# A change to a kernel

A Trainium2 kernel in Tile. Each change is traced through the code before it is run; then its result is given, and at the end why.

## The inputs

From the reference program:

~~~python
D_MODEL = 1024
BATCH = 1
SEQ = 256
DEPTH = 2
N_EVEN = (DEPTH + 1) // 2
N_ODD = DEPTH // 2
EPS = 1e-6
LRU_WIDTH = D_MODEL // 2
LRU_BLOCKS = 8
LRU_BLOCK = LRU_WIDTH // LRU_BLOCKS
CONV_W = 4
LRU_C = 8.0
FOX_HEADS = 8
FOX_HEAD_DIM = (D_MODEL // 2) // FOX_HEADS
FOX_WIDTH = FOX_HEADS * FOX_HEAD_DIM
Q_BLOCK = 128
EVEN_SPLITS = [LRU_WIDTH, 2 * LRU_WIDTH, 2 * LRU_WIDTH + FOX_WIDTH, 2 * LRU_WIDTH + 2 * FOX_WIDTH, 2 * LRU_WIDTH + 3 * FOX_WIDTH]
EVEN_IN = 2 * LRU_WIDTH + 3 * FOX_WIDTH + FOX_HEADS
GLA_HEADS = 4
GLA_DK = (D_MODEL // 2) // GLA_HEADS
GLA_DV = D_MODEL // GLA_HEADS
GLA_RANK = 16
GLA_TAU = 16.0
GLA_CHUNK = 64
GLA_KW = GLA_HEADS * GLA_DK
GLA_VW = GLA_HEADS * GLA_DV
ODD_SPLITS = [GLA_KW, 2 * GLA_KW, 2 * GLA_KW + GLA_VW, 2 * GLA_KW + 2 * GLA_VW]
ODD_IN = 2 * GLA_KW + 2 * GLA_VW + GLA_RANK
D_FF = 2816
N_EXPERTS = 8
TOP_K = 2
D_FF_EXPERT = 3584
kernel_name = "hybrid_rglru_fox_gla_moe"
~~~

The reference program's inputs, by name, type and shape:

~~~text
x: float32 [1, 256, 1024]
norm_mix: float32 [2, 1024]
norm_ffn: float32 [2, 1024]
norm_final: float32 [1024]
ev_w_in: float32 [1, 1024, 2568]
ev_conv_w: float32 [1, 4, 512]
ev_conv_b: float32 [1, 512]
ev_ga_w: float32 [1, 8, 64, 64]
ev_ga_b: float32 [1, 512]
ev_gx_w: float32 [1, 8, 64, 64]
ev_gx_b: float32 [1, 512]
ev_lambda: float32 [1, 512]
ev_f_b: float32 [1, 8]
ev_w_out: float32 [1, 1024, 1024]
ev_ffn_w1: float32 [1, 1024, 2816]
ev_ffn_w3: float32 [1, 1024, 2816]
ev_ffn_w2: float32 [1, 2816, 1024]
od_w_in: float32 [1, 1024, 3088]
od_gate_w2: float32 [1, 16, 512]
od_gate_b: float32 [1, 512]
od_head_norm: float32 [1, 1024]
od_w_out: float32 [1, 1024, 1024]
od_router: float32 [1, 1024, 8]
od_exp_w1: float32 [1, 8, 1024, 3584]
od_exp_w3: float32 [1, 8, 1024, 3584]
od_exp_w2: float32 [1, 8, 3584, 1024]
~~~

## The kernel

This version passes the check below. Parts that the changes do not touch are left out, as marked.

~~~python
from contextlib import ExitStack, contextmanager
import concourse.bass as bass
import concourse.tile as tile
from concourse import mybir
F32 = mybir.dt.float32
F32R = mybir.dt.float32r
BF16 = mybir.dt.bfloat16
U32 = mybir.dt.uint32
I32 = mybir.dt.int32
AF = mybir.ActivationFunctionType
ALU = mybir.AluOpType
AX = mybir.AxisListType
P = 128
T = 256
NB = T // P
D = 1024
KD = D // P
# ... lines 18 to 23 left out
E8 = 8
FE = 3584
NC_E = FE // 512
HALF = E8 // 2
STEPS = [(e + s, c) for e in range(HALF) for c in range(NC_E) for s in (0, HALF)]
RAW = 3
FINE = 4
WARM = 4, 2
CUTS = 2
RAW_ORDER = "raw", "x0", "x1", "raw", "raw"
TOK_SUBS = 2
# ... lines 35 to 42 left out
def _build(ctx, tc, nc, a, out, dump, stop):
    V, S, G, PE, SP = nc.vector, nc.scalar, nc.gpsimd, nc.tensor, nc.sync
# ... lines 45 to 47 left out
    const = ctx.enter_context(pool("const"))
# ... lines 49 to 51 left out
    wsp = ctx.enter_context(pool("wsp", 1, "right"))
    spare = pool("wspare", 1, "right")
    wsq = ctx.enter_context(spare)
# ... lines 55 to 74 left out
    def load(src, name, cuts=1, between=None):
# ... lines 76 to 79 left out
        t = wraw[tag != "raw"].tile([P, 4096], F32, tag=tag, name=name)
# ... lines 81 to 88 left out
    def loose(ins):
        return ins
    def half_steps(raw, name, n=2, cuts=1):
        r, steps = [], []
        for i in range(n):
            q = slot[0] % slot[1]
            hl = (wsp, wsq)[q == 3].tile([P, 2, 2048], F32R, tag=f"w{q}", name=f"{name}s{i}")
            slot[0] += 1
            h, l = hl[:, 0, :], hl[:, 1, :]
            part = raw[:, i * 2048:(i + 1) * 2048]
# ... lines 99 to 104 left out
    def halves(raw, name, n=2, cuts=1, each=loose):
# ... lines 106 to 109 left out
    def split(dh, dl, src, each=loose, copy=S.copy):
        h = each(copy(dh, src))
        each(V.tensor_sub(dl, src, dh.bitcast(F32)))
        return h
    def mm3(ps, st, mv, first, last, each=None):
# ... lines 115 to 122 left out
    gnp = ctx.enter_context(pool("gnp"))
    def gain(i, q=S):
        g = gnp.tile([P, D], F32, tag="gn", name=f"gn{i}")
        q.dma_start(g, a["gn"][i:i + 1, :].to_broadcast([P, D]))
        return g
    g0 = gnp.tile([1, D], F32, tag="gn", name="gn0")
# ... lines 129 to 133 left out
    ident = cm[:, CM_ID:CM_ID + P]
    onesb = const.tile([P, P], BF16, name="onesb")
    tw = const.tile([P, 2, 64], F32, tag="tw", name="tw")
    triub = tw[:, 0].bitcast(BF16)
    wr = tw[:, 1].rearrange("p (k e) -> p k e", k=KD)
    mh = const.tile([P, 1], F32, name="mh")
    V.memset(mh, -0.5)
    def rstd_of(ss, n, name, scale, r=None, each=loose):
        v = sm.tile([P, n], F32, tag="rv", name=f"{name}v")
        each(V.tensor_scalar(v, ss, scale, EPS, op0=ALU.mult, op1=ALU.add))
# ... lines 144 to 148 left out
    def norm_stat(x, name, each=loose):
        xn = nrm.tile([P, D], F32, tag="xn", name=f"{name}n")
        ss = sm.tile([P, 1], F32, tag="ss", name=f"{name}s")
        each(S.activation(xn, x, AF.Square, accum_out=ss))
        return xn, rstd_of(ss, 1, name, 1.0 / D, None, each)
    def norm_half(xn, x, r, g, half, each=loose):
# ... lines 155 to 158 left out
        V.scalar_tensor_tensor(xn, x, r, g, op0=ALU.mult, op1=ALU.mult)
# ... lines 160 to 171 left out
    def proj_S(ws, xT, evac, name, mid=None, each=None):
        for hf in range(2):
            H, L = ws[hf]
            H = H.rearrange("p (k c) -> p k c", k=KD)
            L = L.rearrange("p (k c) -> p k c", k=KD)
# ... lines 177 to 185 left out
    def proj_M(ws, xT, evac, name):
        for b in range(NB):
            c = slice(b * P, (b + 1) * P)
            for i, w in enumerate(ws):
                ps = pj(f"{name}{b}{i}")
                for k in range(KD):
                    H, L = (t.rearrange("p (k c) -> p k c", c=512)[:, k % 4, :] for t in w[k // 4])
                    mm3(ps, (xT[0][:, k, c], xT[1][:, k, c]), (H, L), k == 0, k == KD - 1)
                evac(b, i, ps)
    def proj_K(w, yT, k0, name):
        for b in range(NB):
            c = slice(b * P, (b + 1) * P)
            for half in range(2):
                ps = pj(f"{name}{b}{half}")
                for k in range(4):
                    H, L = (t.rearrange("p (k c) -> p k c", c=D)[:, k % 2, half * 512:half * 512 + 512] for t in w[k // 2])
# ... lines 202 to 206 left out
    def log1p_exp_neg_abs(o, z, e, u, each=loose):
        each(S.activation(e, z, AF.Abs))
        each(S.activation(e, e, AF.Exp, scale=-1.0))
        V.tensor_scalar(u, e, 1.0, None, op0=ALU.add)
        V.scalar_tensor_tensor(e, u, 1.0, e, op0=ALU.subtract, op1=ALU.subtract)
        each(S.activation(o, u, AF.Ln))
        each(S.activation(u, o, AF.Exp, scale=-1.0))
# ... lines 214 to 217 left out
    with banks(a=2, b=2, c=2):
# ... lines 219 to 233 left out
        pin = tc.keep_in_program_order
# ... lines 235 to 247 left out
        with pool("ev") as ev:
# ... lines 249 to 254 left out
            NR = 80
# ... lines 256 to 280 left out
            part = ev.tile([NR, T], BF16, name="part")
# ... lines 282 to 335 left out
            st = ev.tile([P, 4, 3 + T], F32, tag="xr", name="st")[:, :, :T]
# ... lines 337 to 359 left out
            hl = qv
# ... lines 361 to 388 left out
            def turned(b, hp, p):
# ... lines 390 to 406 left out
            def out_part(w, yT, b, half, ps, ks):
                c = slice(b * P, (b + 1) * P)
                for k in ks:
                    H, L = (t.rearrange("p (k c) -> p k c", c=D)[:, k % 2, half * 512:half * 512 + 512] for t in w[k // 2])
                    mm3(ps, (yT[0][:, k, c], yT[1][:, k, c]), (H, L), k == 0, k == 3, pin)
            todo = [(b, hp) for b in range(NB) for hp in range(4)]
# ... lines 413 to 415 left out
            f130, more = half_steps(load(a["ffn13"][0], "f130"), "f130", cuts=2)
# ... lines 417 to 479 left out
    with banks(a=2, b=4):
        gains = gains1
        xT = fT
        with pool("fn", 2) as fn:
            acc = {(b, half): pb(f"fy{b}{half}") for b in range(NB) for half in range(2)}
            def down(s, hid, w2, b, halfs=range(2), each=None):
                H, L = (t.rearrange("p (k c) -> p k c", c=D) for t in w2)
# ... lines 487 to 491 left out
            def up_tok(s, w, hid, b, mid=None):
                c = slice(b * P, b * P + P)
                ps = pa(f"pu{s}{b}")
                for hf in range(2):
                    H, L = (t.rearrange("p (k c) -> p k c", k=KD) for t in w[hf])
# ... lines 497 to 510 left out
            def new_hid(s):
                return tuple(fn.tile([P, 2, T], F32R, tag=f"h{i}", name=f"hid{i}{s}", bufs=3) for i in range(2))
            ws, hids, w2s = {}, {}, {}
            def get_w(s, each=loose):
                ws[s] = f130 if s == 0 else halves(load(a["ffn13"][s], f"f13{s}"), f"f13{s}", each=each)
                hids[s] = new_hid(s)
            def get_w2(s):
                n = min(2, NSUB - s)
                for i, w in enumerate(halves(load(a["ffn2"][s // 2][:, :n * 2048], f"f2{s}"), f"f2{s}", n)):
# ... lines 520 to 523 left out
            split(*steps[0], pin)
            xn, r = norm_stat(res[:, 1, :], "n11", pin)
            pin(V.scalar_tensor_tensor(xn, res[:, 1, :], r, gains, op0=ALU.mult, op1=ALU.mult))
            split(*steps[1], pin)
            rests = [up_tok(0, ws[0], hids[0], 0)]
            def turn():
                rests.pop(0)()
            rests.append(up_tok(1, ws[1], hids[1], 0, lambda: to_T(xn, xT, 1, "n11", each=pin)))
            for s in range(2):
                rests.append(up_tok(s, ws[s], hids[s], 1, turn))
            turn()
            todo = list(range(TOK_SUBS))
            for s in range(TOK_SUBS, NSUB):
                get_w(s)
                hs = fn.tile([P, 2, T], F32, tag="hs", name=f"hs{s}")
                def up(hf, ps, hs=hs, hid=hids[s]):
                    if hf == 0:
                        S.activation(hs, ps, AF.Silu)
                    else:
                        V.tensor_mul(hs, hs, ps)
                        split(hid[0], hid[1], hs)
                proj_S(ws[s], xT, up, f"pf{s}", turn if rests else None)
                while todo and todo[0] < NSUB - LAST_SUBS and (len(todo) > 1 or s > TOK_SUBS):
                    d = todo.pop(0)
# ... lines 548 to 553 left out
                todo.append(s)
            for d in todo:
# ... lines 556 to 562 left out
            for b in range(NB):
                for i, d in enumerate(todo):
                    for half in range(2):
                        down(d, hids[d], w2s[d], b, (half,), pin)
                        if d == todo[-1]:
                            pin(resid(b, half, acc[b, half]))
                    if not b and i == 0:
                        split(*o_steps[0], pin)
                    if b and i == 0:
                        pin(V.scalar_tensor_tensor(xn, res[:, 0, :], r, gains2, op0=ALU.mult, op1=ALU.mult))
                        split(*o_steps[1], pin)
                    if b and i == 1:
                        to_T(xn, oT, 0, "n20", each=pin)
                        pin(S.copy(o_steps[2][0], o_steps[2][2]))
# ... lines 577 to 582 left out
    pin = tc.keep_in_program_order
    xT = oT
    def high(step):
        pin(S.copy(step[0], step[2]))
    def low(step):
        pin(V.tensor_sub(step[1], step[2], step[0].bitcast(F32)))
    def mov(w, b, ps, ks=range(KD)):
        c = slice(b * P, (b + 1) * P)
        for k in ks:
            H, L = (t.rearrange("p (k c) -> p k c", c=512)[:, k % 4, :] for t in w[k // 4])
            mm3(ps, (xT[0][:, k, c], xT[1][:, k, c]), (H, L), k == 0, k == KD - 1, pin)
    with pool("od") as od:
# ... lines 595 to 606 left out
        junk = od.tile([P, T], BF16, name="gjunk")
# ... lines 608 to 619 left out
        def value(b, i, ps):
            return pin(S.copy(v[:, b, i * 512:i * 512 + 512], ps))
        low(o_steps[2])
        ps = pj("pov00")
        mov(ov0, 0, ps)
        pin(V.scalar_tensor_tensor(xn, res[:, 1, :], r, gains2, op0=ALU.mult, op1=ALU.mult))
        split(*o_steps[3], pin)
        split(wls[0], wls[1], wl, pin)
        value(0, 0, ps)
        ps = pj("pov01")
# ... lines 630 to 632 left out
        last = value(0, 1, ps)
        with tc.issue_after(last.ins):
# ... lines 635 to 639 left out
        ps = pj("pov10")
# ... lines 641 to 648 left out
        for hp in range(2):
            pz = pb(f"pz{hp}")
            for s in range(2):
                h = 2 * hp + s
                pin(PE.matmul(pz[:, s * T:(s + 1) * T], gw2[:, h * P:(h + 1) * P], lr, start=True, stop=True))
# ... lines 654 to 658 left out
        pin(S.activation(t1, t1, AF.Exp, scale=-1.0))
        pin(V.tensor_scalar(t2, t1, 1.0, None, op0=ALU.add))
        pin(V.scalar_tensor_tensor(t1, t2, 1.0, t1, op0=ALU.subtract, op1=ALU.subtract))
        value(1, 0, ps)
        split(*steps[1], pin)
        pin(S.activation(bc, t2, AF.Ln))
        pin(S.activation(t2, bc, AF.Exp, scale=-1.0))
        ps = pj("pov11")
# ... lines 667 to 669 left out
        split(*q_steps[0], pin)
        pin(V.scalar_tensor_tensor(z, z, 0.0, bc, op0=ALU.min, op1=ALU.subtract))
        for h in range(GH):
            pin(V.tensor_tensor_scan(bc[:, h, :], keep, z[:, h, :], 0.0, op0=ALU.mult, op1=ALU.add))
# ... lines 674 to 681 left out
        pin(S.activation(eb, bc, AF.Exp, scale=tau))
        pin(S.activation(en, bc, AF.Exp, scale=-tau))
        pin(S.activation(el, z, AF.Exp, scale=tau))
        low(q_steps[1])
        def swish(b, half, ps):
            c = slice(half * 512, half * 512 + 512)
            pin(S.activation(sg[:, b, c], ps, AF.Silu))
# ... lines 689 to 697 left out
        def put_q(hf, ps):
            o = slice(2 * hf, 2 * hf + 2)
            pin(V.scalar_tensor_tensor(qd[:, o, :], ps, float(P) ** -0.5, eb[:, o, :], op0=ALU.mult, op1=ALU.mult))
            if hf == 0:
                for step in k_steps:
                    split(*step, pin)
            split(*g_steps[hf], pin)
        def put_k(hf, ps):
            o = slice(2 * hf, 2 * hf + 2)
            pin(V.tensor_mul(ki[:, o, :], en[:, o, :], ps))
            pin(V.tensor_mul(ks[:, o, :], el[:, o, :], ps))
            split(*o0_steps[hf], pin)
# ... lines 710 to 713 left out
        def inner(b):
            ps = pt_(f"pks{b}")
            c = slice(b * P, b * P + P)
            for h in range(GH):
                pin(PE.transpose(ps[:, h * P:(h + 1) * P], ks[:, h, c], ident))
            pin(S.copy(kst[:, b], ps.rearrange("p (h c) -> p h c", h=GH)))
            ps = pt_(f"psc{b}")
            for h in range(GH):
                pin(PE.matmul(ps[:, h * P:(h + 1) * P], ki[:, h, c], qd[:, h, c], start=True, stop=True))
            pin(V.copy_predicated(sT[:, b], gmask.unsqueeze(1).to_broadcast([P, GH, P]),
                                  ps.rearrange("p (h c) -> p h c", h=GH)))
        st = [t4("st0", "bc"), t4("st1", "el"), t4("st2")]
        def states(n):
            r, b = slice(GC * (n % 2), GC * (n % 2) + GC), n // 2
            for h in range(GH):
                ps = (pb, pt_)[h % 2](f"pst{h}{n}")
                pin(PE.matmul(ps[:, :T], kst[r, b, h, :], v[r, b, h * T:(h + 1) * T], start=True, stop=True))
                if n == 0:
                    pin(S.copy(st[0][:, h, :], ps[:, :T]))
                else:
                    pin(V.scalar_tensor_tensor(st[n][:, h, :], st[n - 1][:, h, :], eb[:, h, n * GC + GC - 1:n * GC + GC],
                                               ps[:, :T], op0=ALU.mult, op1=ALU.add))
        yT = pairT(act, "gT", "xT")
        def heads(b):
            pss = []
            for hp in range(2):
                ps = pj(f"pgo{b}{hp}")
                pss.append(ps)
                for s in range(2):
# ... lines 743 to 745 left out
                    if b:
                        pin(PE.matmul(q, sT[:, b, h, :], vh, start=True, stop=False))
                    for i in range(2):
                        n = 2 * b + i
                        c = slice(GC * i, GC * i + GC)
                        if not b:
                            pin(PE.matmul(q[c, :], sT[:, b, h, c], vh, start=True, stop=n == 0))
                        if n:
                            pin(PE.matmul(q[c, :], qd[:, h, n * GC:n * GC + GC], st[n - 1][:, h, :], start=False, stop=True))
                for s in range(2):
                    pin(S.activation(junk, ps[:, s * T:(s + 1) * T], AF.Square, accum_out=gss[:, b, 2 * hp + s:2 * hp + s + 1]))
            return pss
        def head_norm(b, pss, r):
            o = sg[:, b, :]
            for h in range(GH):
                c = slice(h * T, h * T + T)
                pin(V.scalar_tensor_tensor(o[:, c], pss[h // 2][:, (h % 2) * T:(h % 2) * T + T], r[:, h:h + 1],
                                           o[:, c], op0=ALU.mult, op1=ALU.mult))
# ... lines 764 to 766 left out
        pin(V.tensor_mul(wr, wr, pc[:, PC_G3:PC_G3 + KD].unsqueeze(2).to_broadcast([P, KD, E8])))
# ... lines 768 to 795 left out
        def out_part(i, w, b, half, ks=range(4)):
            if (b, half) not in acc:
                acc[b, half] = pj(f"poo{b}{half}")
            c = slice(b * P, b * P + P)
            for k in ks:
                H, L = (t.rearrange("p (k c) -> p k c", c=D)[:, k % 2, half * 512:half * 512 + 512] for t in w[k // 2])
                mm3(acc[b, half], (yT[0][:, 4 * i + k, c], yT[1][:, 4 * i + k, c]), (H, L),
                    i == 0 and k == 0, i == 1 and k == 3, pin)
        for half in range(2):
            out_part(0, oo0, 0, half)
        to_T(sg[:, 1, :], yT, 1, "go1", each=pin)
    gains = gain(3)
    mo = ctx.enter_context(pool("mo"))
    xs = mo.tile([P, NB, D], F32, name="xs")
    gates = mo.tile([P, NB, E8], F32, name="gates")
    pos = mo.tile([P, NB, E8], F32, name="pos")
    cnt = mo.tile([1, E8 + 1], I32, name="cnt")
    iota = cm[:, CM_IOTA:CM_IOTA + P]
    iota8 = cm[:, CM_I8:CM_I8 + 8]
    sel = mo.tile([P, NB, E8], BF16, name="sel")
    mx = mo.tile([P, NB, 8], F32, name="mx8")
    oh = mo.tile([P, NB, 2, E8], F32, name="oh8")
# ... lines 818 to 824 stand in the diff
    def onehots(e, off, name, pp=None, blocks=range(NB), each=loose, twice=False):
        if pp is None:
            pp = home(e).tile([P, NB, P], F32, tag="pp", name=f"{name}pp")
        for b in blocks:
            if off:
                each(V.tensor_scalar(pp[:, b, :], iota, float(off), pos[:, b, e:e + 1], op0=ALU.add, op1=ALU.is_equal))
            elif twice:
                each(V.tensor_scalar(pp[:, b, 0:64], iota[:, 0:64], pos[:, b, e:e + 1], None, op0=ALU.is_equal))
                each(V.tensor_scalar(pp[:, b, 64:], iota[:, 64:], back[:, e:e + 1], pos[:, b, e:e + 1],
                                     op0=ALU.add, op1=ALU.is_equal))
            else:
                each(V.tensor_scalar(pp[:, b, :], iota, pos[:, b, e:e + 1], None, op0=ALU.is_equal))
        return pp
    def slots(pp, e, name, each=loose):
        pt = home(e).tile([P, T], F32R, tag="pt", name=f"{name}pt")
        ps = pt_(f"{name}p")
        for b in range(NB):
            each(PE.transpose(ps[:, b * P:(b + 1) * P], pp[:, b, :], ident))
        for b in range(NB):
            each(PE.matmul(ps[:, T:T + E8], pp[:, b, :], gates[:, b, :], start=b == 0, stop=b == NB - 1))
        each(S.copy(pt, ps[:, :T]))
        gs = sm.tile([P, 1], F32, tag=f"gs{e // HALF}", name=f"{name}s")
        each(V.tensor_copy(gs, ps[:, T + e:T + e + 1]))
        return gs, pt
    def gather(pp, blocks, pss):
        for b in blocks:
            for j in range(KD // 4):
                for q in range(4):
# ... lines 853 to 863 stand in the diff
        def out_done(b, half):
            c = slice(half * 512, half * 512 + 512)
            pin(resid(b, half, acc[b, half]))
            pin(S.activation(ex.tile([P, 512], BF16, tag="pt", name=f"n3j{b}{half}"), res[:, b, c], AF.Square,
                             accum_out=s3[:, b, half:half + 1]))
        def out_gain(b, half):
            c = slice(half * 512, half * 512 + 512)
            pin(V.tensor_mul(xs[:, b, c], res[:, b, c], gains[:, c]))
        def out_scale(b):
            ss = sm.tile([P, 1], F32, tag="ss", name=f"n3s{b}")
            pin(V.tensor_add(ss, s3[:, b, 0:1], s3[:, b, 1:2]))
            rstd_of(ss, 1, f"n3{b}", 1.0 / D, rs3[:, b:b + 1])
            return pin(S.activation(xs[:, b, :], xs[:, b, :], AF.Copy, scale=rs3[:, b:b + 1]))
        def route_T(b, j):
            ps = pt_(f"n3t{b}{j}")
            for q in range(4):
                k = 4 * j + q
                pin(PE.transpose(ps[:, q * P:(q + 1) * P], res[:, b, k * P:(k + 1) * P], ident))
            mT[b, j] = (nrm if j else ex).tile([P, 4, P], F32, tag="xn" if j else "hid", name=f"mT{b}{j}")
            pin(S.copy(mT[b, j], ps.rearrange("p (q t) -> p q t", q=4)))
        def logits(b, j):
            if j == 0:
                plg[b] = pb(f"plg{b}")
            for k in range(4 * j, 4 * j + 4):
                pin(PE.matmul(plg[b][:, :E8], mT[b, j][:, k % 4, :], wr[:, k, :], start=k == 0, stop=k == KD - 1))
        def top2(b):
            lg = plg[b][:, :E8]
# ... lines 891 to 893 left out
            pin(V.tensor_tensor(oh[:, b], iota8.unsqueeze(1).to_broadcast([P, 2, E8]),
                                mi[:, 0:2].unsqueeze(2).to_broadcast([P, 2, E8]), op=ALU.is_equal))
            pin(V.tensor_add(sel[:, b, :], oh[:, b, 0, :], oh[:, b, 1, :]))
        def count(b):
            ps = pb(f"pcs{b}")
            if b:
                pin(PE.matmul(ps[:, :E8], onesb, sel[:, 0, :], start=True, stop=False))
            pin(PE.matmul(ps[:, :E8], triub, sel[:, b, :], start=b == 0, stop=True))
            pin(V.tensor_mul(pos[:, b, :], ps[:, :E8], sel[:, b, :]))
            return onehots(0, 0, "oh0", pp, (b,), pin)
        def fill(n):
            for _ in range(n):
                pin(next(g0))
# ... lines 907 to 909 left out
        m000, steps = half_steps(load(a["moe"][0, 0, 0], "m000"), "m000", cuts=2)
        first = [m000]
        for half in range(2):
# ... lines 913 to 915 left out
        for half in range(2):
# ... lines 917 to 924 left out
        for half in range(2):
# ... lines 926 to 935 left out
        pss = [pj(f"ga0{j}") for j in range(2)]
        g0 = gather(pp, range(NB), pss)
        count(0)
# ... lines 939 to 942 left out
        fill(2)
        route_T(1, 1)
        out_gain(1, 1)
        logits(1, 0)
        fill(2)
        logits(1, 1)
        scaled = out_scale(1)
        low(steps[2])
        top2(1)
        fill(4)
        count(1)
        low(steps[3])
# ... lines 955 to 961 stand in the diff
    if stop == 3:
        return done()
    wraw.append(ctx.enter_context(pool("wrawx", 1, "right")))
    wraw[1].tile([P, 4096], F32, tag="x0", name="x0")
# ... lines 966 to 972 stand in the diff
            pin(PE.matmul(ps[:, :E8], onesb, sel[:, b, :], start=b == 0, stop=b == NB - 1))
        return ps
    def route_rest(ps):
        cf = sm.tile([1, E8 + 1], F32, tag="cf", name="cf")
# ... lines 977 to 992 stand in the diff
            pin(V.tensor_scalar(w[:, 0:2], mx[:, b, 0:2], mx[:, b, 0:1], rs3[:, b:b + 1], op0=ALU.subtract, op1=ALU.mult))
            pin(S.activation(w[:, 0:2], w[:, 0:2], AF.Exp, accum_out=w[:, 2:3]))
            pin(V.reciprocal(w[:, 3:4], w[:, 2:3]))
            pin(V.tensor_scalar(w[:, 0:2], w[:, 0:2], w[:, 3:4], None, op0=ALU.mult))
            pin(V.tensor_scalar(gates[:, b, :], oh[:, b, 0, :], w[:, 0:1], None, op0=ALU.mult))
            pin(V.scalar_tensor_tensor(gates[:, b, :], oh[:, b, 1, :], w[:, 1:2], gates[:, b, :], op0=ALU.mult,
                                       op1=ALU.add))
        dump("gates", gates)
    def gated(gs, py, half, name, each=loose):
        y2 = (more if half else nrm).tile([P, 2, 512], F32R, tag="xn", name=f"{name}y{half}")
        yh, yl = y2[:, 0, :], y2[:, 1, :]
        each(S.activation(yh, py[half], AF.Copy, scale=gs))
        each(V.scalar_tensor_tensor(yl, py[half], gs, yh.bitcast(F32), op0=ALU.mult, op1=ALU.subtract))
        return yh, yl
    def scatter(pt, y2, half, name, each=loose):
        pss = [pt_(f"{name}{b}{half}") for b in range(NB)]
        for b in range(NB):
            for i in range(2):
                each(PE.matmul(pss[b], pt[:, b * P:(b + 1) * P], y2[i], start=i == 0, stop=i == 1))
        return lambda: [each(resid(b, half, pss[b])) for b in range(NB)]
    def combine(gs, pt, py, name):
        for half in range(2):
            scatter(pt, gated(gs, py, half, name), half, name)()
    def hidden_T(hs, name, each):
        ps = pt_(f"{name}t")
# ... lines 1018 to 1056 stand in the diff
            each(S.activation(hid, res[:, b, c], AF.Square, accum_out=fs[b][:, half:half + 1]))
            if not half:
                G.tensor_tensor(fins[1][:, b, :], res[:, b, c], fins[0][:, c], op=ALU.mult)
    def final_out():
        each = pin
        y = gnp.tile([P, NB, 512], F32, tag="gn", name="y")
        rs = []
        for b in range(NB):
            ss = sm.tile([P, 1], F32, tag="ss", name=f"nf{b}")
            each(V.tensor_add(ss, fs[b][:, 0:1], fs[b][:, 1:2]))
            rs.append(rstd_of(ss, 1, f"nf{b}", 1.0 / D))
        for b in range(NB):
            rg = fins[1]
            S.activation(rg[:, b, :], rg[:, b, :], AF.Copy, scale=rs[b])
            each(V.scalar_tensor_tensor(y[:, b, :], res[:, b, 512:], rs[b], fins[0][:, 512:], op0=ALU.mult, op1=ALU.mult))
            SP.dma_start(out[b * P:(b + 1) * P, 0:512], rg[:, b, :])
            SP.dma_start(out[b * P:(b + 1) * P, 512:], y[:, b, :])
    N = len(STEPS)
    order = []
    for n in range(N + 1):
        if n < N:
            order += [(n, r) for r in range(4)]
        if n:
            order += [(n, r) for r in (4, 5)]
    after, then = {}, {}
    def at(where, n, r, f, first=False):
        if n == 0:
            r = min(r, 3)
        if n == N and r < 4:
            n, r = N - 1, 5
        k = where.setdefault((n, r), [])
        k.insert(0 if first else len(k), f)
    def weights(i):
        n, r = order[i]
        e, c = STEPS[n if r < 4 else n - 1]
        half = r % 2
        cuts = CUTS if n >= N - FINE else 1
        if not half:
            raws[0] = load(a["moe"][e, c, r // 2], f"m{r // 2}{e}{c}", cuts)
        q = slot[0] % slot[1]
# ... lines 1097 to 1115 stand in the diff
            pin(V.tensor_mul(hid, hid, phs[n][1]))
# ... lines 1117 to 1139 stand in the diff
            def gates_of():
                pts[e] = slots(pps[e], e, f"sl{e}", pin)
            at(then, n, 0, hots)
            at(after, n, 5, gates_of)
        if c == NC_E - 1:
            def add(half):
                adds[e, half]()
            def weighted(half):
                y2s[e, half] = gated(pts[e][0], py, half, f"cb{e}", pin)
            def spread(half):
                adds[e, half] = scatter(pts[e][1], y2s[e, half], half, f"cb{e}", pin)
            if n < N - 1:
                at(then, n + 1, 4, lambda: weighted(0))
                at(after, n + 1, 5, lambda: spread(0))
                at(then, n + 1, 5, lambda: add(0))
                at(then, n + 1, 5, lambda: weighted(1))
                w = (n + 2, 3) if n + 2 < N else (N, 4)
                at(after, *w, lambda: spread(1))
                at(then, *w, lambda: add(1))
            else:
                def fin_load():
                    fs[:] = [sm.tile([P, 2], F32, tag="fs", name=f"fs{b}") for b in range(NB)]
                    fin = act.tile([P, 2, D], F32, tag="xTh", name="fin")
                    fins[:] = fin[:, 0, :], fin[:, 1, :].rearrange("p (b c) -> p b c", b=NB)
                    S.dma_start(fins[0], a["gn"][4:5, :].to_broadcast([P, D]))
                at(then, n, 0, fin_load)
                at(then, n + 1, 4, lambda: weighted(0))
                at(then, n + 1, 5, lambda: add(0))
                at(then, n + 1, 5, lambda: weighted(1))
                at(then, n + 1, 5, lambda: final_part(0, pin))
                at(then, n + 1, 5, lambda: spread(1))
                at(then, n + 1, 5, lambda: add(1))
                middle[:] = [lambda: spread(0)]
    def tokens(e, n0, r0, rs):
        def hots():
            pps[e] = onehots(e, 0, f"oh{e}", each=pin)
        def take(j):
            if not j:
                xes[e] = expert_in(e)
            pss[j] = pt_(f"ga{e}{j}")
            for b in range(NB):
                for q in range(4):
                    k = slice((4 * j + q) * P, (4 * j + q) * P + P)
                    pin(PE.matmul(pss[j][:, q * P:(q + 1) * P], xs[:, b, k], pps[e][:, b, :],
                                  start=b == 0 and q == 0, stop=b == NB - 1 and q == 3))
# ... lines 1185 to 1191 stand in the diff
        if n == 0:
            tokens(HALF, 0, 0, ((0, 1), (0, 2)))
            at(then, 0, 1, route_gates)
        elif c == NC_E - 1 and HALF <= e < E8 - 1:
# ... lines 1196 to 1225 stand in the diff
    final_out()
    over = nc.values_load(cnt[0:1, E8:E8 + 1], min_val=0, max_val=T)
    with tc.If(over > P):
        for e in range(E8):
            pp = onehots(e, P, f"voh{e}")
            g = slots(pp, e, f"vsl{e}")
            xy = act.tile([P, 2, D], F32, tag="xTl", name=f"vx{e}")
            xg = xy[:, 0, :].rearrange("p (k s) -> p k s", k=KD)
            pss = [pa(f"vga{e}{j}") for j in range(2)]
            for _ in gather(pp, range(NB), pss):
                pass
            for j in range(2):
                V.tensor_copy(xg[:, 4 * j:4 * j + 4, :], pss[j].rearrange("p (q s) -> p q s", q=4))
            ya = xy[:, 1, :]
            V.memset(ya, 0.0)
            with tc.For_i(0, NC_E, 1) as c:
                ph = []
                for i in range(2):
                    w = load(a["moe"][e, bass.ds(c, 1), i][0], f"vm{i}{e}").rearrange("p (k c) -> p k c", c=512)
                    ps = pa(f"vph{i}{e}")
                    for k in range(KD):
                        PE.matmul(ps, xg[:, k, :], w[:, k, :], start=k == 0, stop=k == KD - 1)
                    ph.append(ps)
                hs = hid
                S.activation(hs, ph[0], AF.Silu)
                V.tensor_mul(hs, hs, ph[1])
                pt4 = pb(f"vt{e}")
                for q in range(4):
                    PE.transpose(pt4[:, q * P:(q + 1) * P], hs[:, q * P:(q + 1) * P], ident)
                hT = gnp.tile([P, 512], F32, tag="gn", name=f"vhT{e}")
                V.tensor_copy(hT, pt4)
                w = load(a["moe"][e, bass.ds(c, 1), 2][0], f"vm2{e}").rearrange("p (h k c) -> p h k c", h=2, k=4)
                for half in range(2):
                    o = slice(half * 512, half * 512 + 512)
                    ps = pb(f"vpy{e}{half}")
                    for k in range(4):
                        PE.matmul(ps, hT[:, k * P:(k + 1) * P], w[:, half, k, :], start=k == 0, stop=k == 3)
                    V.tensor_add(ya[:, o], ya[:, o], ps)
            combine(*g, [ya[:, 0:512], ya[:, 512:]], f"vcb{e}")
        for half in range(2):
# ... lines 1266 to 1279 left out
def pack(x, norm_mix, norm_ffn, norm_final, ev_w_in, ev_conv_w, ev_conv_b, ev_ga_w, ev_ga_b, ev_gx_w, ev_gx_b,
# ... lines 1281 to 1286 left out
    xr, yr, q, k, v, fl = (w[:, s] for s in (slice(0, 512), slice(512, 1024), slice(1024, 1536), slice(1536, 2048),
                                             slice(2048, 2560), slice(2560, 2568)))
# ... lines 1289 to 1291 left out
    for i, g in enumerate((ev_ga_w[0], ev_gx_w[0])):
        for n in range(8):
            s = slice(64 * (n % 2), 64 * (n % 2) + 64)
# ... lines 1295 to 1299 left out
    for at, vec in ((PC_CONVB, ev_conv_b), (PC_GAB, ev_ga_b), (PC_GXB, ev_gx_b), (PC_LAM, ev_lambda),
                    (PC_GATEB, od_gate_b)):
        pc[:, at:at + 4] = _cols(vec[0])
# ... lines 1303 to 1310 left out
    r["gn"] = np.stack([norm_mix[0], norm_ffn[0], norm_mix[1], norm_ffn[1], norm_final, od_head_norm[0]])
# ... lines 1312 to 1331 left out
    r["odr"] = np.ascontiguousarray(od_router[0].reshape(KD, P, E8).transpose(1, 0, 2))
    moe = np.empty((E8, NC_E, 3, P, 4096), f)
    for i, w in enumerate((od_exp_w1[0], od_exp_w3[0])):
        moe[:, :, i].reshape(E8, NC_E, P, KD, 512)[:] = w.reshape(E8, KD, P, NC_E, 512).transpose(0, 3, 2, 1, 4)
    moe[:, :, 2].reshape(E8, NC_E, P, 2, 4, 512)[:] = od_exp_w2[0].reshape(E8, NC_E, 4, P, 2, 512).transpose(0, 1, 3, 4, 2, 5)
    r["moe"] = moe
    return r
def kernel(**inputs):
# ... lines 1340 to 1344 left out
    for name, v in pack(**{k: np.asarray(v) for k, v in inputs.items()}).items():
        v = np.ascontiguousarray(v)
        arrays["in_" + name] = v
        aps[name] = nc.dram_tensor("in_" + name, v.shape, mybir.dt.from_np(v.dtype), kind="ExternalInput").ap()
    out = nc.dram_tensor("out_0", (1, T, D), F32, kind="ExternalOutput").ap()
# ... lines 1350 to 1353 left out
~~~

## The check

Each version is built for the chip and then run in the instruction-level simulator with its race detector on. The run must end, and the outputs must be finite and agree with the reference within bounds. A version can fail by a data race, a semaphore race, a deadlock, NaN or inf, wrong values, a read of memory that it has not written, or a refusal by the build. The simulator fills memory that was never written with NaN and refuses most reads of bytes that still belong to an earlier tile. Tile gives a tile its slot at its first write; tiles of one tag take their slots in the order in which the code first writes them, while other ready work may be reordered; a deadlock over slots is found when the kernel is built.

## Change 1, to the kernel above

~~~diff
--- before.py
+++ after.py
@@ -818,7 +818,6 @@
     rs3 = mo.tile([P, NB], F32, name="rs3")
     ex = ctx.enter_context(pool("ex"))
     flags = {}
-    few = mo.tile([P, E8], F32, name="few")
     back = mo.tile([P, E8], F32, name="back")
     def home(e):
         return ex if e < HALF else more
@@ -853,11 +852,11 @@
                     c = slice((4 * j + q) * P, (4 * j + q) * P + P)
                     yield PE.matmul(pss[j][:, q * P:(q + 1) * P], xs[:, b, c], pp[:, b, :],
                                     start=b == 0 and q == 0, stop=b == NB - 1 and q == 3)
-    def gathered(j, ps, xe, each=loose):
-        k = slice(4 * j, 4 * j + 4)
-        return split(xe[:, k, :, 0], xe[:, k, :, 1], ps.rearrange("p (q s) -> p q s", q=4), each)
     def expert_in(e):
-        return act.tile([P, KD, P, 2], F32R, tag=("xTh", "xTl")[e // HALF], name=f"xe{e}")
+        return (act.tile([P, KD, 2, P], F32R, tag=("xTh", "xTl")[e // HALF], name=f"xe{e}"),
+                more.tile([P, KD, 64], F32, tag=f"xf{e // HALF}", name=f"xf{e}") if either(e) else None)
+    def either(e):
+        return e > 0
     if True:
         mT = {}
         s3 = sm.tile([P, NB, 2], F32, tag="w2", name="s3")
@@ -955,7 +954,8 @@
         xe = expert_in(0)
         for j in range(2):
             fill(4)
-            gathered(j, pss[j], xe, pin)
+            k = slice(4 * j, 4 * j + 4)
+            split(xe[0][:, k, 0], xe[0][:, k, 1], pss[j].rearrange("p (q s) -> p q s", q=4), pin)
         xes = {0: xe}
         dump("h3", res); dump("pos", pos)
     stage.__exit__(None, None, None)
@@ -966,7 +966,27 @@
     more = ctx.enter_context(pool("more", 1, "right"))
     ctx.enter_context(banks(b=4, a=2))
     hid = ex.tile([P, 512], F32, tag="hid", name="hid")
-    moved = []
+    junk = mo.tile([P, 2], F32, name="junk")
+    kinds = {S: mybir.EngineType.Activation, V: mybir.EngineType.DVE, PE: mybir.EngineType.PE}
+    def one_of(e, q, many, few):
+        if not either(e):
+            return many()
+        with tc.issue_after(next(i for i in reversed(nc.cur_bb.bb.instructions) if i.engine == kinds[q])):
+            with tc.If(flags[e][q] > 64) as cmp:
+                many()
+            with cmp.Else():
+                few()
+    def nothing(q, n=1):
+        for _ in range(n):
+            if q is S:
+                pin(S.copy(junk[:, 0:1], mh))
+            else:
+                pin(V.memset(junk[:, 1:2], 0.0))
+    def pair(e, dh, dl, src, raw, part, at=(slice(None),)):
+        one_of(e, S, lambda: [pin(S.copy(dh[:, c], src[:, c])) for c in at],
+               lambda: pin(S.copy(raw, part)) if raw is not None else nothing(S, len(at)))
+        one_of(e, V, lambda: [pin(V.tensor_sub(dl[:, c], src[:, c], dh[:, c].bitcast(F32))) for c in at],
+               lambda: nothing(V, len(at)))
     def route_counts():
         ps = pt_("pcnt")
         for b in range(NB):
@@ -977,16 +997,14 @@
         pin(V.tensor_copy(cf[:, :E8], ps[0:1, :E8]))
         pin(V.tensor_reduce(cf[:, E8:], cf[:, :E8], axis=AX.X, op=ALU.max))
         pin(V.tensor_copy(cnt, cf))
-        pin(V.tensor_scalar(few, ps[:, :E8], 64.5, None, op0=ALU.is_lt))
-        pin(V.tensor_scalar(back, few, -64.0, None, op0=ALU.mult))
-        shift = const.tile([P, P], F32R, tag="tw", name="shift")
-        pin(V.memset(shift.bitcast(F32), 0.0))
-        pin(V.tensor_copy(shift[:, 0::2], ident[:, 1::2]))
-        moved.append(shift)
-    def route_flags():
-        for e in range(1, E8):
-            flags[e] = nc.values_load(cnt[0:1, e:e + 1], engines=(mybir.EngineType.PE,), min_val=0, max_val=T,
-                                      skip_runtime_bounds_check_because="a count of T tokens")
+        pin(V.tensor_scalar(back, ps[:, :E8], 64.5, -64.0, op0=ALU.is_lt, op1=ALU.mult))
+    def route_flags(e):
+        for q, kind in kinds.items():
+            last = next(i for i in reversed(nc.cur_bb.bb.instructions) if i.engine == kind)
+            with tc.issue_after(last):
+                flags.setdefault(e, {})[q] = nc.values_load(
+                    cnt[0:1, e:e + 1], engines=(kind,), min_val=0, max_val=T,
+                    skip_runtime_bounds_check_because="a count of T tokens")
     def route_gates():
         for b in range(NB):
             w = sm.tile([P, 4], F32, tag="w2", name=f"w2{b}")
@@ -1018,39 +1036,39 @@
         for q in range(4):
             each(PE.transpose(ps[:, q * P:(q + 1) * P], hs[:, q * P:(q + 1) * P], ident))
         return ps
-    def hidden(ps, name, each):
-        hT = gnp.tile([P, 4, 2, P], F32R, tag="gn", name=name)
-        split(hT[:, :, 0], hT[:, :, 1], ps.rearrange("p (q s) -> p q s", q=4), each)
-        return hT
-    def either(e, c):
-        return e > 0 and (e, c) != (HALF, 0)
-    def products(e, c, todo):
-        todo = [todo[i:i + 4] for i in range(0, len(todo), 4)]
-        def three():
-            for four in todo:
-                for ps, t, w, first, _ in four:
-                    for i in range(2):
-                        pin(PE.matmul(ps, t[i], w[0], start=first and i == 0, stop=False))
-                for ps, t, w, _, last in four:
-                    pin(PE.matmul(ps, t[0], w[1], start=False, stop=last))
-        if not either(e, c):
-            return three()
-        with tc.issue_after(next(i for i in reversed(nc.cur_bb.bb.instructions) if i.engine == mybir.EngineType.PE)):
-            with tc.If(flags[e] > 64) as cmp:
-                three()
-            with cmp.Else():
-                for four in todo:
-                    for ps, t, w, first, _ in four:
-                        pin(PE.matmul(ps, t[2], w[0], start=first, stop=False))
-                    for ps, t, w, _, last in four:
-                        for h in (slice(0, 256), slice(256, 512)):
-                            pin(PE.matmul(ps[:, h], t[2], w[1][:, h], start=False, stop=last and h.start > 0))
-    def tok_k(xe, k):
-        return xe[:, k, :, 0], xe[:, k, :, 1], xe[:, k, 0:64, :].rearrange("p s x -> p (s x)")
-    def hid_k(hT, k):
-        return hT[:, k, 0], hT[:, k, 1], hT[:, k].rearrange("p x s -> p (x s)")[:, 0::2]
-    def fold(r, ps):
-        pin(PE.matmul(ps, moved[0], r, start=False, stop=True, skip_group_check=True))
+    def hidden(e, ps, name, last):
+        if last:
+            q = len(order) % 4
+            hT = (wsp, wsq)[q == 3].tile([P, 2, 2048], F32R, tag=f"w{q}", name=name)[:, 0, 0:1024]
+        else:
+            hT = gnp.tile([P, 1024], F32R, tag="gn", name=name)
+        hT = hT.rearrange("p (k x s) -> p k x s", k=4, x=2)
+        hf = more.tile([P, 4, P], F32, tag="hf", name=f"{name}f") if either(e) else None
+        v = ps.rearrange("p (q s) -> p q s", q=4)
+        pair(e, hT[:, :, 0], hT[:, :, 1], v, hf, v)
+        return hT, hf
+    def gathered(e, j, ps, xe):
+        k = slice(4 * j, 4 * j + 4)
+        v = ps.rearrange("p (q s) -> p q s", q=4)
+        pair(e, xe[0][:, k, 0], xe[0][:, k, 1], v, xe[1][:, k], v[:, :, 0:64])
+    def products(e, todo):
+        def whole():
+            for ps, t, _, w, first, _ in todo:
+                for i in range(2):
+                    pin(PE.matmul(ps, t[:, i], w[0], start=first and i == 0, stop=False))
+            for ps, t, _, w, _, last in todo:
+                pin(PE.matmul(ps, t[:, 0], w[1], start=False, stop=last))
+        def tiles():
+            for i, (ps, _, st, w, first, last) in enumerate(todo):
+                cuts = ((1, 1), (2, 1), (1, 2), (2, 2))[i] if todo[0][4] else (1 + i % 2, 2 - i % 2)
+                for x in range(2):
+                    for s in range(2):
+                        if x < cuts[s]:
+                            m = 256 // cuts[s]
+                            c = slice(256 * s + m * x, 256 * s + m * x + m)
+                            pin(PE.matmul(ps[64 * s:64 * s + 64, c], st, w[2][:, c], start=first, stop=last,
+                                          skip_group_check=True))
+        one_of(e, PE, whole, tiles)
     def final_part(half, each=loose):
         c = slice(half * 512, half * 512 + 512)
         for b in range(NB):
@@ -1097,19 +1115,14 @@
         slot[0] += 1
         hl = (wsp, wsq)[q == 3].tile([P, 2, 2048], F32R, tag=f"w{q}", name=f"m{r // 2}{e}{c}s{half}")
         m = 2048 // cuts
-        for k in range(cuts):
-            k = slice(k * m, k * m + m)
-            split(hl[:, 0, k], hl[:, 1, k], raws[0][:, half * 2048:half * 2048 + 2048][:, k], pin)
-        return hl[:, 0, :], hl[:, 1, :]
+        raw = raws[0][:, half * 2048:half * 2048 + 2048]
+        pair(e, hl[:, 0, :], hl[:, 1, :], raw, None, None, [slice(k * m, k * m + m) for k in range(cuts)])
+        return hl[:, 0, :], hl[:, 1, :], raw
     raws = [None]
-    phs, corrs, tps, hTs, pps, pss, pts, y2s, adds = {}, {}, {}, {}, {}, {}, {}, {}, {}
+    phs, tps, hTs, pps, pss, pts, y2s, adds = {}, {}, {}, {}, {}, {}, {}, {}
     pys = [[pb(f"py{s}{half}") for half in range(2)] for s in range(2)]
     def plan(n, e, c):
-        folded = either(e, c)
         py = pys[e // HALF]
-        def corr(i):
-            corrs[i] = more.tile([P, 512], F32R, tag=f"c{i}", name=f"corr{i}{e}{c}")
-            pin(S.activation(corrs[i], phs[n][i], AF.Copy, scale=few[:, e:e + 1]))
         def silu():
             pin(S.activation(hid, phs[n][0], AF.Silu))
         def mul():
@@ -1117,23 +1130,16 @@
         def turn():
             tps[n] = hidden_T(hid, f"hT{e}{c}", pin)
         def turned():
-            hTs[n] = hidden(tps[n], f"hT{e}{c}", pin)
-        if folded:
-            at(then, n, 1, lambda: corr(0))
-            at(after, n, 2, lambda: fold(corrs[0], phs[n][0]))
-            at(then, n, 2, silu)
-            at(then, n, 3, lambda: corr(1))
-            at(after, n, 4, lambda: fold(corrs[1], phs[n][1]))
-            at(then, n, 4, mul, n == N - 1)
-        else:
-            at(then, n, 1, silu)
-            at(then, n, 3, mul)
-        if n < N - 1:
-            at(after, n + 1, 1, turn)
-            at(then, n + 1, 1, turned)
-        else:
-            at(after, n, 5, turn, True)
-            at(after, n, 5, turned)
+            hTs[n] = hidden(e, tps[n], f"hT{e}{c}", n == N - 1)
+        at(then, n, 1, silu)
+        at(then, n, 3, mul)
+        w = (n + 1, 0) if n < N - 1 else (n, 4)
+        at(after, *w, turn)
+        at(then, *w, turned)
+        if either(e) and c == 0:
+            at(then, n, 1, lambda: [pin(V.memset(py[half], 0.0)) for half in range(2)])
+        if c == 4 and e % HALF < HALF - 1 or n == 0:
+            at(then, n, 0, lambda: route_flags((e + 1) if n else HALF))
         if c == 3:
             def hots():
                 pps[e] = onehots(e, 0, f"os{e}", each=pin, twice=e > 0)
@@ -1185,7 +1191,7 @@
         at(then, n0, r0, hots)
         for j, r in enumerate(rs):
             at(after, *r, lambda j=j: take(j))
-            at(then, *r, lambda j=j: gathered(j, pss[j], xes[e], pin))
+            at(then, *r, lambda j=j: gathered(e, j, pss[j], xes[e]))
     fs, fins, middle = [], [], []
     for n, (e, c) in enumerate(STEPS):
         plan(n, e, c)
@@ -1196,30 +1202,31 @@
             tokens(e + 1 - HALF, n - 1, 4, ((n, 2), (n, 4)))
             tokens(e + 1, n, 4, ((n + 1, 2), (n + 1, 4)))
     cps = []
-    at(after, 1, 0, lambda: cps.append(route_counts()))
-    at(then, 1, 0, lambda: route_rest(cps[0]))
-    at(after, 1, 5, route_flags)
-    ready = [w for piece in first for w in piece]
+    at(after, 0, 0, lambda: cps.append(route_counts()))
+    at(then, 0, 0, lambda: route_rest(cps[0]), True)
+    ready = [(*w, None) for piece in first for w in piece]
     for i, (n, r) in enumerate(order):
         while len(ready) < (i + 4 if i + 4 < len(order) else len(order) - (i < len(order) - 2)):
             ready.append(weights(len(ready)))
         e, c = STEPS[n if r < 4 else n - 1]
-        H, L = (t.rearrange("p (k c) -> p k c", c=512) for t in ready[i])
+        w = [t and t.rearrange("p (k c) -> p k c", c=512) for t in ready[i]]
         half = r % 2
         if r < 4:
             if not half:
                 phs.setdefault(n, []).append(pa(f"ph{r // 2}{e}{c}"))
-            todo = [(phs[n][r // 2], tok_k(xes[e], 4 * half + k), (H[:, k, :], L[:, k, :]), half + k == 0, half + k == 4)
-                    for k in range(4)]
+            t = xes[e]
+            todo = [(phs[n][r // 2], t[0][:, 4 * half + k], t[1][:, 4 * half + k] if either(e) else None,
+                     [x and x[:, k, :] for x in w], half + k == 0, half + k == 4) for k in range(4)]
         else:
-            todo = [(pys[e // HALF][half], hid_k(hTs[n - 1], k), (H[:, k, :], L[:, k, :]), c == 0 and k == 0,
-                     c == NC_E - 1 and k == 3) for k in range(4)]
+            t = hTs[n - 1]
+            todo = [(pys[e // HALF][half], t[0][:, k], t[1][:, k, 64 * (k // 2):64 * (k // 2) + 64] if either(e) else None,
+                     [x and x[:, k, :] for x in w], c == 0 and k == 0, c == NC_E - 1 and k == 3) for k in range(4)]
         if middle and i == len(order) - 1:
-            products(e, c, todo[:3])
+            products(e, todo[:3])
             middle[0]()
-            products(e, c, todo[3:])
+            products(e, todo[3:])
         else:
-            products(e, c, todo)
+            products(e, todo)
         for f in after.get((n, r), []) + then.get((n, r), []):
             f()
     final_part(1, pin)
~~~

### Trace

1. Hunks in order.
- H1: drops tile `few` from `mo`.
- H2: drops the old `gathered`. `xe` becomes [P, KD, 2, P]. Adds `xf` [P, KD, 64] F32 in `more`, tags xf0/xf1. `either(e)` is now `e > 0`.
- H3: expert 0's split is inlined on the new layout.
- H4: adds `junk`, `one_of` (an If/Else per engine on `flags[e][q] > 64`), `nothing`, `pair`.
- H5: `back` comes from one instruction; `shift` (tag tw) goes; `route_flags(e)` loads a count on three engines.
- H6: `hidden` adds `hf` [P, 4, P] in `more`; the last `hT` moves to a weight slot; `products` gets `whole` and `tiles`; `fold` goes.
- H7: `weights` splits through `pair` and returns `raw`; `corr` goes.
- H8: new schedule, `py` memsets, flag loads.
- H9, H10: new `gathered` call; counts move to (0,0); `ready` entries become triples.

2. Are the flags there before use? STEPS: n=0 (0,0), n=1 (4,0), n=2 (0,1), up to N=56. `order`: i=0..3 are (0,0..3), i=4..7 are (1,0..3), i=8,9 are (1,4),(1,5). The lines filling `first` are printed: `first = [m000]`, so `ready` starts with two entries. At i=0 the loop asks for `len(ready) < 4`, so `weights(4)`, for expert 4, is traced at i=1. At i=0 `route_counts` runs, then `route_rest` (inserted first), then `route_flags(4)`, then `hots`. So `flags[4]` exists at i=1, and `cnt` is written before it is loaded. Were `first` longer than 4, the call would come later still. `c == 4` loads e+1 for e = 0,1,2,4,5,6, ahead of `tokens` at c=6.

3. Which branch runs? 256 tokens × 2 choices over 8 experts average 64, so some experts take `tiles` and some `whole`. Both need tracing.

4. Up-projection in `tiles`. At r=0, `todo[0][4]` is True (`half + k == 0`), so cuts are (1,1),(2,1),(1,2),(2,2). For i=0: s=0 writes `ps[0:64, 0:256]` and s=1 writes `ps[64:128, 256:512]`, both `start=True`. Does the second start clear the first group's bits? The Trainium skill, PSUM — Partial Sum Buffer, states that a first matmul clears bits over the bank only in the quadrants it writes. s=0 owns quadrants 0-1, s=1 quadrants 2-3, and each gets one uncut start. Later k accumulate over columns 0:128 and 128:256 (s=0) or 256:384 and 384:512 (s=1). The sums are whole. The count is 2+3+3+4 = 12, equal to `whole`'s 8+4. At r=1, cuts alternate (1,2),(2,1), 3 each, again 12.

5. What of the other half of the bank? `ps[0:64, 256:512]` and `ps[64:128, 0:256]` get no write in `tiles`, for any k. `phs[n]` holds new tiles each step: `pa(f"ph{r // 2}{e}{c}")`. Next, `silu` runs `S.activation(hid, phs[n][0], AF.Silu)` over all [128, 512], outside any If, and `mul` reads all of `phs[n][1]`. No memset covers `phs`; the added memset names only `py[half]`. In the old Else branch the matmuls wrote all 128 partitions × 512 columns. With `banks(b=4, a=2)` the two a banks rotate between `ph` tiles, the transposes and the gather tiles; the definitions of `pa` and `pt_` are left out. Whichever tile held the bank before, the two unwritten blocks hold that tile's bytes. The simulator refuses such a read. First occurrence: `silu` at (n,1) of the first expert above 0 with count ≤ 64, as early as n=1 for expert 4. This is fault G.

6. Would the values be right apart from that? The transposes give `v[:, q, s]`: for q=0,1 (hidden 0:256) valid tokens sit in s=0:64, for q=2,3 in s=64:128. The slice `64 * (k // 2)` picks exactly these. So stale data is copied into `hf` but never multiplied; the arithmetic is sound and only the read itself offends.

7. Down-projection in `tiles`. `st` is [128, 64]. Output is `py[half][0:64, 0:256]` and `[64:128, 256:512]`; the rest stays at the memset's 0. With `twice`, `back = -64` makes `pp[:, b, 64:]` repeat slots 0:64, so the scatter adds rows s and s+64, one of which is 0 in each column. That sums correctly. For the split last step, `todo[3:]` has `todo[0][4]` False and i=0: cuts (1,2), no start, harmless. The memset at (n,1), c=0, follows `weighted(1)` of the previous expert on that side: for e=1, n=14, the step n=12 placed `weighted` at (13,4),(13,5). The first product comes at (15,4). Tile orders these PSUM accesses.

8. Bytes written only in one branch. In `few`, `hl`, `hT` and `xe[0]` are not written and `tiles` reads only `raw`, `xf`, `hf`. In `many`, `xf` and `hf` are not written and `whole` does not read them. All three engines load the same `cnt[0:1, e]` and compare with 64, matching `64.5` in `back`. `junk` is only written; `mh` is set at the start.

9. Does the longer life of `raw` deadlock? It now lives until the products of its second half. At iteration i, `ready` reaches index i+3. For even i the newest load is pair i+2 while pair i is in use: 2 raws. For odd i, `weights(i+3)` loads pair i+3 while i-1 and i+1 are live: 3 raws. RAW_ORDER cycles 3 raw slots plus x0, x1. In the run raw, raw, raw (positions 3, 4, 0) three slots serve three live loads, and the slot reused was read by products already traced. No cycle shows. The body of `load` is partly left out.

10. Last `hT`. `len(order)` = 6×56 = 336, q=0, tag w0. `turned` runs at (55,4), i=332, when `ready` needs `i + 4 < len(order)`: 336 < 336 fails, so the bound is 336-1 = 335. Index 335 is deferred until i=334. If slot and index agree mod 4, w0 last held 332, whose products are already traced, and 333, 334, 335 use w1..w3. No clash appears; the phase of `slot[0]` is set in lines left out.

11. Legality and space. Matmuls in `tiles` use F32 on both operands, outputs start at partitions 0 and 64, at most 256 columns: all within one bank. `more` gains 2×2048 + 2048 = 6144 bytes and loses c0, c1 (4096): +2048, offset elsewhere by the smaller tw tag. The total cannot be formed. How single-engine If blocks with cross-engine waits build, the Trainium skill does not say; the `nothing` padding equalises instruction counts per branch (S: cuts against cuts; V likewise; `raw` copy 1 against 1).

12. Weighing. Flags, accumulation bits, slot counts and values close. The open fault is step 5: whole-bank reads of `phs` after `tiles` wrote two of four blocks. It occurs on every schedule once any expert from 1 to 7 has at most 64 tokens, which is very likely with a mean of 64. A build refusal or deadlock from the per-engine If blocks would come earlier but is not shown by the printed lines. Forecast: the simulator stops at `silu` on a read of another tile's PSUM bytes.

Verdict before the run: it reads memory that it has not written, or goes out of bounds (chance of passing: 17 in 100).

### Result

The version read memory that it had not written, or went out of bounds.

~~~text
RuntimeError: Attempt to read data for psum tensor ph040_4051 (id: 156) accessed memory that's potentially conflicting with
  - ph000_3901 (line 66, 
~~~

## Trying a fix

Step 5 found this: `ph040_4051` is `ph{r // 2}{e}{c}` for expert 4, column 0, and `ph000_3901` is expert 0's earlier tile; line 66 belongs to that one, and the message is cut there. Zeros before the branch cover both readers; `py` already has them.

~~~diff
--- before.py
+++ after.py
@@ -1215,4 +1215,6 @@
             if not half:
                 phs.setdefault(n, []).append(pa(f"ph{r // 2}{e}{c}"))
+                if either(e):
+                    pin(V.memset(phs[n][-1], 0.0))
             t = xes[e]
             todo = [(phs[n][r // 2], t[0][:, 4 * half + k], t[1][:, 4 * half + k] if either(e) else None,
~~~

Each `ph` tile of experts 1 to 7 is whole before its first matmul. `start=True` clears bits, not data, so the unwritten blocks stay zero, while `whole` overwrites all of them. The new Vector write waits for `silu` or `mul` of the step before, both traced earlier, so no cycle appears; no space is added. The remaining risk is the later If blocks, which the stopped run never reached. Chance of passing: 66 in 100.

The patched version passed the check.

The pass confirms that zeros written before the branch make both whole-bank reads defined for experts 1 to 7; the patched version was not run on a chip. The cure is wider than needed: it also zeroes the blocks that matmuls overwrite and the banks of experts that take `whole`, so their first matmul waits for Vector too. The no-cycle argument rested on the left-out `pa`; the build bears it out.

## Why change 1 failed

The rule is the checker's: the simulator refuses most reads of bytes that still belong to an earlier tile, `silu`'s here among them. Before the change both branches wrote all 128 partitions × 512 columns, which protected the unguarded `silu` and `mul`. By the code only the checker objects to the old read, provided the stale values stay in the columns of `hf` that no product uses; that was not tested on a chip. Where that proviso holds, the zeros change no output: they make the read defined, which is what the checker asks.

The trace in hindsight. Step 5 decided it. Two side remarks do not hold. Step 11 counts a smaller tw tag as a saving, but `shift` ([P, P] F32R) and `tw` ([P, 2, 64] F32) are both 512 bytes per partition. Step 5 has the two a banks rotate among `ph`, transpose and gather tiles; the message points against this, since `ph100` and `ga41` each fill a whole bank in between, yet the conflict named is with `ph000`.

Recounts hold: 2+3+3+4 = 12, N = 56, `len(order)` = 336, `more` +2048 bytes, three live raws.

Steps 9 and 10 rested on left-out lines (`load`, the phase of `slot[0]`), step 5 on `pa` and `pt_`, and step 11 formed no space total. The first run reached simulation, so the per-engine If blocks, slots and space build. The patched version keeps those lines and the `hf` slices, and its pass bears out the conclusions of steps 2, 4, 6, 7, 9 and 10 in the simulator only. For step 6 it shows that the slices pick the valid tokens; with zeros in the unwritten blocks it cannot test that stale values there would have done no harm, which rests on the code. No second fault showed.

To carry over. When a change leaves part of a fresh tile unwritten on some path, as `tiles` does with `ph`, list the blocks written on each path and compare them with the range of every later reader of that tile, including readers the change leaves untouched.
